# Hand the first FFN chunk's back-part low split from VectorE to GpSimd, and reorder the latent-row and chunk-2 split work in token mixing

A Trainium2 kernel in raw Bass, reviewed for correctness before it was run.

## The reference

~~~python
import math
import jax, jax.numpy as jnp
from jax import lax
import numpy as np
D_MODEL = 1024
BATCH = 1
SEQ = 256
DEPTH = 2
HEAD_DIM = 64
N_HEADS = D_MODEL // HEAD_DIM
H_DSA = N_HEADS // 2
H_FOX = N_HEADS - H_DSA
D_LATENT = D_MODEL // 8
H_IDX = 8
D_IDX = 64
TOPK_MAX = 256
Q_BLOCK = 128
D_FF = ((8 * D_MODEL // 3 + 127) // 128) * 128
N_BUCKETS = 32
MAX_DISTANCE = 128
EPS = 1e-6
NEG = -1e30
kernel_name = 'hybrid_dsa_fox_macaron'
def rms_norm(x, g):
    xf = x.astype(jnp.float32)
    y = xf * lax.rsqrt(jnp.mean(xf * xf, axis=-1, keepdims=True) + EPS)
    return (y * g.astype(jnp.float32)).astype(x.dtype)
def swiglu(x, w_gate, w_up, w_down):
    return (jax.nn.silu(x @ w_gate) * (x @ w_up)) @ w_down
def t5_bucket(dist):
    n = jnp.maximum(dist, 0)
    max_exact = N_BUCKETS // 2
    nf = jnp.maximum(n, 1).astype(jnp.float32)
    large = max_exact + (jnp.log(nf / max_exact) / math.log(MAX_DISTANCE / max_exact)
                         * (N_BUCKETS - max_exact)).astype(jnp.int32)
    large = jnp.minimum(large, N_BUCKETS - 1)
    return jnp.where(n < max_exact, n, large)
def to_blocks(a):
    b, s = a.shape[:2]
    return jnp.moveaxis(a.reshape((b, s // Q_BLOCK, Q_BLOCK) + a.shape[2:]), 1, 0)
def from_blocks(a):
    nb, b, qb = a.shape[:3]
    return jnp.moveaxis(a, 0, 1).reshape((b, nb * qb) + a.shape[3:])
def dsa_attention(q, c_kv, q_idx, k_idx, w_idx, w_uk, w_uv, rel_bias):
    b, s = q.shape[:2]
    k_sel = min(TOPK_MAX, s // 4)
    q_lat = jnp.einsum('bshd,chd->bshc', q, w_uk)
    key_pos = jnp.arange(s)
    def block(args):
        blk, ql, qi, wi = args
        t = blk * Q_BLOCK + jnp.arange(Q_BLOCK)
        rel = jnp.einsum('bqhd,bsd->bqhs', qi, k_idx).astype(jnp.float32) * (D_IDX ** -0.5)
        score = jnp.einsum('bqh,bqhs->bqs', wi.astype(jnp.float32) * (H_IDX ** -0.5), jax.nn.relu(rel))
        score = jnp.where(key_pos[None, None, :] <= t[None, :, None], score, NEG)
        _, idx = lax.top_k(score, k_sel)
        c_sel = jax.vmap(lambda cb, ib: cb[ib])(c_kv, idx)
        dist = t[None, :, None] - idx
        bias = jnp.moveaxis(rel_bias[t5_bucket(dist)], -1, 2)
        logits = (jnp.einsum('bqhc,bqkc->bqhk', ql, c_sel).astype(jnp.float32) * (HEAD_DIM ** -0.5)
                  + bias.astype(jnp.float32))
        logits = jnp.where((dist >= 0)[:, :, None, :], logits, NEG)
        p = jax.nn.softmax(logits, axis=-1).astype(c_kv.dtype)
        return jnp.einsum('bqhk,bqkc->bqhc', p, c_sel)
    nb = s // Q_BLOCK
    o_lat = from_blocks(lax.map(block, (jnp.arange(nb), to_blocks(q_lat), to_blocks(q_idx), to_blocks(w_idx))))
    return jnp.einsum('bshc,chd->bshd', o_lat, w_uv)
def fox_attention(q, k, v, log_f):
    b, s = q.shape[:2]
    cum = jnp.cumsum(log_f, axis=1)
    cum_k = jnp.moveaxis(cum, 1, 2)
    key_pos = jnp.arange(s)
    def block(args):
        blk, qb, cq = args
        t = blk * Q_BLOCK + jnp.arange(Q_BLOCK)
        logits = (jnp.einsum('bqhd,bshd->bhqs', qb, k).astype(jnp.float32) * (HEAD_DIM ** -0.5)
                  + jnp.moveaxis(cq, 1, 2)[..., None] - cum_k[:, :, None, :])
        logits = jnp.where(key_pos[None, None, None, :] <= t[None, None, :, None], logits, NEG)
        p = jax.nn.softmax(logits, axis=-1).astype(v.dtype)
        return jnp.einsum('bhqs,bshd->bqhd', p, v)
    nb = s // Q_BLOCK
    return from_blocks(lax.map(block, (jnp.arange(nb), to_blocks(q), to_blocks(cum))))
def token_mixing(h, w_in, b_forget, g_ckv, w_uk, w_uv, w_out, rel_bias):
    b, s, _ = h.shape
    sizes = [H_DSA * HEAD_DIM, D_LATENT, H_IDX * D_IDX, D_IDX, H_IDX, 3 * H_FOX * HEAD_DIM, H_FOX]
    points = []
    acc = 0
    for sz in sizes[:-1]:
        acc += sz
        points.append(acc)
    proj = h @ w_in
    q_a, c_raw, q_i, k_i, w_i, qkv_f, f_logit = jnp.split(proj, points, axis=-1)
    q_a = q_a.reshape(b, s, H_DSA, HEAD_DIM)
    c_kv = rms_norm(c_raw, g_ckv)
    q_i = q_i.reshape(b, s, H_IDX, D_IDX)
    qkv_f = qkv_f.reshape(b, s, 3, H_FOX, HEAD_DIM)
    log_f = jax.nn.log_sigmoid(f_logit.astype(jnp.float32) + b_forget.astype(jnp.float32))
    o_a = dsa_attention(q_a, c_kv, q_i, k_i, w_i, w_uk, w_uv, rel_bias)
    o_f = fox_attention(qkv_f[:, :, 0], qkv_f[:, :, 1], qkv_f[:, :, 2], log_f)
    o = jnp.concatenate([o_a.reshape(b, s, H_DSA * HEAD_DIM), o_f.reshape(b, s, H_FOX * HEAD_DIM)], axis=-1)
    return o @ w_out
def setup_inputs(seed: int = 0) -> dict:
    key = jax.random.key(seed)
    ks = jax.random.split(key, 20)
    in_width = H_DSA * HEAD_DIM + D_LATENT + H_IDX * D_IDX + D_IDX + H_IDX + 3 * H_FOX * HEAD_DIM + H_FOX
    f32 = jnp.float32
    def nrm(k, shape, fan_in):
        return jax.random.normal(k, shape, f32) * (fan_in ** -0.5)
    def gain(k, shape):
        return 1.0 + 0.05 * jax.random.normal(k, shape, f32)
    return {
        'x': jax.random.normal(ks[0], (BATCH, SEQ, D_MODEL), f32),
        'ffn1_norm': gain(ks[1], (DEPTH, D_MODEL)),
        'ffn1_gate': nrm(ks[2], (DEPTH, D_MODEL, D_FF), D_MODEL),
        'ffn1_up': nrm(ks[3], (DEPTH, D_MODEL, D_FF), D_MODEL),
        'ffn1_down': nrm(ks[4], (DEPTH, D_FF, D_MODEL), D_FF),
        'mix_norm': gain(ks[5], (DEPTH, D_MODEL)),
        'w_in': nrm(ks[6], (DEPTH, D_MODEL, in_width), D_MODEL),
        'b_forget': 2.0 + 3.0 * jax.random.uniform(ks[7], (DEPTH, H_FOX), f32),
        'ckv_norm': gain(ks[8], (DEPTH, D_LATENT)),
        'w_uk': nrm(ks[9], (DEPTH, D_LATENT, H_DSA, HEAD_DIM), D_LATENT),
        'w_uv': nrm(ks[10], (DEPTH, D_LATENT, H_DSA, HEAD_DIM), D_LATENT),
        'w_out': nrm(ks[11], (DEPTH, D_MODEL, D_MODEL), D_MODEL),
        'ffn2_norm': gain(ks[12], (DEPTH, D_MODEL)),
        'ffn2_gate': nrm(ks[13], (DEPTH, D_MODEL, D_FF), D_MODEL),
        'ffn2_up': nrm(ks[14], (DEPTH, D_MODEL, D_FF), D_MODEL),
        'ffn2_down': nrm(ks[15], (DEPTH, D_FF, D_MODEL), D_FF),
        'rel_bias': 0.5 * jax.random.normal(ks[16], (N_BUCKETS, H_DSA), f32),
        'final_norm': gain(ks[17], (D_MODEL,)),
    }
def reference(x, ffn1_norm, ffn1_gate, ffn1_up, ffn1_down, mix_norm, w_in, b_forget, ckv_norm,
              w_uk, w_uv, w_out, ffn2_norm, ffn2_gate, ffn2_up, ffn2_down, rel_bias, final_norm):
    h = x
    for l in range(DEPTH):
        h = h + 0.5 * swiglu(rms_norm(h, ffn1_norm[l]), ffn1_gate[l], ffn1_up[l], ffn1_down[l])
        h = h + token_mixing(rms_norm(h, mix_norm[l]), w_in[l], b_forget[l], ckv_norm[l],
                             w_uk[l], w_uv[l], w_out[l], rel_bias)
        h = h + 0.5 * swiglu(rms_norm(h, ffn2_norm[l]), ffn2_gate[l], ffn2_up[l], ffn2_down[l])
    return rms_norm(h, final_norm)
_drawn_inputs = setup_inputs
def setup_inputs(seed=0):
    import zlib
    import numpy as np
    out = dict(_drawn_inputs(seed))
    spreads = {}
    factors = {}
    for name, (base, spread) in spreads.items():
        noise = np.random.default_rng([zlib.crc32(name.encode()), seed]).standard_normal(out[name].shape)
        drawn = base * np.exp(spread * noise) if base else spread * noise
        out[name] = __import__('jax').numpy.asarray(drawn.astype(out[name].dtype))
    for name, factor in factors.items():
        out[name] = (out[name] * factor).astype(out[name].dtype)
    return out
~~~

## The kernel before

This version passed the check below.

Parts that the change does not touch are left out, as marked.

~~~python
from contextlib import ExitStack
import numpy as np
import concourse.bass as bass
from concourse import mybir
F32 = mybir.dt.float32
F32R = mybir.dt.float32r
BF16 = mybir.dt.bfloat16
ALU = mybir.AluOpType
ACT = mybir.ActivationFunctionType
P = 128
D = 1024
S = 256
S3 = 3 * P
DEPTH = 2
NB = S // P
KT = D // P
HD = 64
NH = 8
TOPK = S // 4
DFF = ((8 * D // 3 + P - 1) // P) * P
NF = DFF // P
NBUCKET = 32
MAXDIST = 128
EPS = 1e-6
NEG = -1e30
TAKEN = -3e38
LOWEST = -3.4e38
SCALE = HD ** -0.5
W_SCALE = NH ** -0.5
UNIT = 1024
FRONT = 2 * UNIT
CHUNK = 3 * UNIT
MIXC = 12
LC = 2 * NF + MIXC
NCHUNK = DEPTH * LC
TAB = 384
TINY = 8
KW = HD + 2 * NH
MIX_USED = [(KT * (P + KW), TINY), (FRONT, UNIT), (FRONT, UNIT), (FRONT, UNIT), (FRONT, UNIT), (FRONT, UNIT),
            (FRONT, TINY), (FRONT, UNIT), (UNIT, TINY), (FRONT, UNIT), (FRONT, UNIT), (UNIT, UNIT)]
NEXT = [(MIX_USED[0], MIX_USED[1][0]), ((FRONT, UNIT), FRONT)] * (DEPTH - 1) + [(MIX_USED[0], MIX_USED[1][0]), ((0, 0), 0)]
KI, QI, KA, QA, FX = 0, 1, 5, 9, 13
NFEAT = 21
NQI = KA - QI
NWIDE = 8
NTILE = 1 + NFEAT - QA - NWIDE
G_FFN1, G_MIX, G_FFN2, G_CKV, G_BF = 0, KT, 2 * KT, 3 * KT, 3 * KT + 1
NG = G_BF + NH
C_ID = 0
C_GN = C_ID + P
C_CM = C_GN + DEPTH * NG
C_NC = C_CM + S
C_U = C_NC + S3
NC = C_U + NB * S
C_OH = NC
def trunk(nc, x, stream, final_gain, consts, rel_bias, out, table):
    with ExitStack() as ctx:
        def sb(name, shape, dt=F32):
            return ctx.enter_context(nc.sbuf_tensor(name, shape, dt))
        def sems(names):
            return [ctx.enter_context(nc.semaphore(n)) for n in names.split()]
# ... lines 62 to 64 left out
        X = sb("X", [P, NB, D])
# ... lines 66 to 138 left out
        ps = ctx.enter_context(nc.psum_tensor("ps", [P, 8, 512], F32))
        GU = 4
        ROWS_FFN, ROWS_MIX = 2, 7
        CB = 2
        KIB = 0
        TABB = 3
        WARMB = 3
        WFB = 3
        SUM = 1
        LOGB, TURNB, PVB, FILLB, VALB = 6, 5, 4, 2, 0
        NPAIR = NH
        TILEB = 5, 4, 3, 2
# ... lines 151 to 159 left out
        hi_front, hi_back = sems("hi_front hi_back")
        w_front, w_back = sems("w_front w_back")
        front_done, back_done = sems("front_done back_done")
        x_ready, ss_out, ms_out, rstd_out, diag_out, rows_mm, rows_out = sems(
# ... lines 164 to 184 left out
        (fin_out,) = sems("fin_out")
        def chunk(l, k, i=0):
            return l * LC + i * 2 + k
        def arrivals(l, k, i=0):
# ... lines 189 to 193 left out
        def _(sp):
# ... lines 195 to 197 left out
                sp.dma_start(raw[:, 0, at], stream[0, :, at]).then_inc(lead_in[g], 16)
            def load_front(s, i):
                sp.dma_start(raw[:, s, 0:FRONT], stream[bass.ds(i * 2 + s, 1), :, 0:FRONT].rearrange(
                    "a p n -> (a p) n")).then_inc(front_in[s], 16)
            def load_back(s, i):
                sp.dma_start(raw[:, s, FRONT:CHUNK], stream[bass.ds(i * 2 + s, 1), :, FRONT:CHUNK].rearrange(
                    "a p n -> (a p) n")).then_inc(back_in[s], 16)
            def reload(i):
                for s in range(2):
                    sp.wait_ge(w_front, (i * 2 + s - 1) * 2)
                    load_front(s, i)
                    sp.wait_ge(w_back, i * 2 + s - 1)
                    load_back(s, i)
            load_front(1, 0)
            load_back(0, 0)
            load_back(1, 0)
            sp.dma_start(cst[:, C_CM:C_U], consts[:, C_CM:C_U]).then_inc(const_in, 16)
            sp.dma_start(tri_raw, consts[:, C_U:NC]).then_inc(tri_in, 16)
            reload(1)
            with sp.Fori(2, NCHUNK // 2) as i:
                reload(i)
            sp.wait_ge(fin_act, 1)
            sp.wait_ge(fin_out, 1)
            sp.dma_start(out[0, :, :], xn[:, 0, :]).then_inc(out_done, 16)
            sp.wait_ge(fin_out, 2)
            sp.dma_start(out[1, :, 0:512], xn[:, 1, 0:512]).then_inc(out_done, 16)
            sp.wait_ge(out_done, 16 * 3)
        @block.gpsimd
        def _(pool):
            nc.gpsimd.memset(mone[:], -1.0)
            nc.gpsimd.memset(mhalf[:], -0.5).then_inc(half_set, 1)
            pool.wait_ge(half_set, 1)
            def power(n):
                for b in range(NB):
                    pool.wait_ge(ms_out, n * NB + b + 1)
                    nc.gpsimd.tensor_tensor(rstd[:, b:b + 1], ms[:, b:b + 1], mhalf[:, b:b + 1],
                                            ALU.pow).then_inc(rstd_out, 1)
            def split_front(l, m, half):
                k = NF + m
                s, at = k % 2, slice(half * UNIT, (half + 1) * UNIT)
                pool.wait_ge(w_front, chunk(l, k) * 2 + half)
                pool.wait_ge(hi_front, chunk(l, k) * 2 + (half + 1))
                nc.gpsimd.tensor_tensor(wlo[:, s, at], raw[:, s, at], whi[:, s, at].bitcast(F32),
                                        ALU.subtract).then_inc(w_front, 1)
            def split_back(l, m):
                k = NF + m
                s, at = k % 2, slice(FRONT, CHUNK)
                pool.wait_ge(w_back, chunk(l, k))
                pool.wait_ge(hi_back, chunk(l, k) + 1)
                nc.gpsimd.tensor_tensor(wlo[:, s, at], raw[:, s, at], whi[:, s, at].bitcast(F32),
                                        ALU.subtract).then_inc(w_back, 1)
            def scale(l, t0, t1):
                for t in range(t0, t1):
                    pool.wait_ge(tsum_out, l * NWIDE + (t + 1))
                    nc.gpsimd.tensor_tensor(feat[:, QA + t, :], tsum[t % 4], rows[:, :], ALU.mult).then_inc(scaled_out, 1)
            def share(l, hh):
                n, s = l * 2 * NH + hh + 1, hh % 4
                pool.wait_ge(pr_out, n)
                nc.gpsimd.tensor_tensor(rinv[:, :, hh], rsum[:, :, hh], mone[:, :], ALU.pow).then_inc(rinv_out, 1)
                pool.wait_ge(rinv_out, n)
                for b, at, m in ((0, slice(0, P), P), (1, slice(P, S3), S)):
                    t = nc.gpsimd.tensor_tensor(pr[:, s, at], pr[:, s, at], rinv[:, b, hh:hh + 1].to_broadcast([P, m]),
                                                ALU.mult)
                t.then_inc(prn_out, 1)
            pool.wait_ge(rb_in, 16)
            pool.wait_ge(table_in, 16)
            nc.gpsimd.tensor_copy(rbhi, rb).then_inc(rb_set, 1)
            nc.gpsimd.tensor_copy(onehot_r, onehot).then_inc(rb_set, 1)
            pool.wait_ge(rb_set, 2)
            nc.gpsimd.tensor_tensor(rblo, rb, rbhi.bitcast(F32), ALU.subtract).then_inc(rb_set, 1)
            up = slice(UNIT, FRONT)
            pool.wait_ge(lead_in[2], 16)
            nc.gpsimd.tensor_copy(whi[:, 0, up], raw[:, 0, up]).then_inc(hi_front, 2)
            pool.wait_ge(hi_front, 2)
            pool.wait_ge(w_front, 1)
            nc.gpsimd.tensor_tensor(wlo[:, 0, up], raw[:, 0, up], whi[:, 0, up].bitcast(F32), ALU.subtract
                                    ).then_inc(w_front, 1)
            LAST = DEPTH * 3
            for l in range(DEPTH):
                power(l * 3)
                if l == 0:
                    pool.wait_ge(tri_in, 16)
                    nc.gpsimd.tensor_copy(tri[:, :, :].rearrange("p b t -> p (b t)"), tri_raw).then_inc(tri_set, 1)
                power(l * 3 + 1)
                pool.wait_ge(cms_out, l + 1)
                nc.gpsimd.tensor_tensor(crstd[:, :], cms[:, :], mhalf[:, :], ALU.pow).then_inc(crstd_out, 1)
                split_front(l, 4, 0)
                scale(l, 0, 1)
                split_front(l, 4, 1)
                scale(l, 1, 2)
                split_back(l, 4)
                scale(l, 2, 3)
                split_front(l, 5, 0)
                scale(l, 3, 4)
                split_front(l, 5, 1)
                scale(l, 4, NWIDE)
                for hh in range(2 * NH):
                    share(l, hh)
                    if hh == 1:
                        pool.wait_ge(decay_in, (l + 1) * 16)
                        pool.wait_ge(const_in, 16)
                    if hh in (1, 3):
                        nc.gpsimd.tensor_tensor(decay[:, :, (hh - 1) * P:hh * P], decay[:, :, hh // 2 * P + P:hh // 2 * P + S],
                                                cmask[:, P:S].unsqueeze(1).to_broadcast([P, NH, P]), ALU.add
                                                ).then_inc(decay_set, 1)
                power(l * 3 + 2)
            pool.wait_ge(fgain_in, 16)
            pool.wait_ge(x_ready, LAST * 2 * NB + 2)
            nc.gpsimd.tensor_tensor(xg[0], X[:, 0, 512:D], fgain[:, 512:D], ALU.mult).then_inc(xg_out[0], 1)
            power(LAST)
        @block.scalar
        def _(act):
            def split_front(l, k, i=0, used=FRONT):
                act.wait_ge(front_in[k % 2], front_arrivals(l, k, i))
                for at in (slice(0, used // 2), slice(used // 2, used)):
                    nc.scalar.copy(whi[:, k % 2, at], raw[:, k % 2, at]).then_inc(hi_front, 1)
            def split_back(l, k, i=0, used=UNIT):
                act.wait_ge(back_in[k % 2], arrivals(l, k, i))
                nc.scalar.copy(whi[:, k % 2, FRONT:FRONT + used],
                               raw[:, k % 2, FRONT:FRONT + used]).then_inc(hi_back, 1)
            def squares(n, b):
                act.wait_ge(x_ready, n * (2 * NB) + (2 * b + 2))
                nc.scalar.activation(xn[:, b, :], X[:, b, :], ACT.Square,
                                     accum_out=ss[:, b:b + 1]).then_inc(ss_out, 1)
            def norm(n, g, l, first=False):
                squares(n, 0)
                if first:
                    act.wait_ge(id_in, 16)
                for k in range(KT):
                    if k % 2 == 0:
                        act.wait_ge(xt_mm, n * (KT // 2) + (k // 2 + 1))
                    nc.scalar.mul(xhi[:, k, :], ps[:, 4 + k // 2, S * (k % 2):S * (k % 2) + S],
                                  gains_all[:, l, g + k:g + k + 1]).then_inc(xhi_out, 1)
                squares(n, 1)
                if first:
                    act.wait_ge(hi_front, 2)
                    split_front(l, 1)
            def ffn(l, phase):
                k0 = phase * (NF + MIXC)
                def step(f, i=0, back=UNIT, front=FRONT):
# ... lines 338 to 349 left out
                    if back:
                        if f > 0:
                            act.wait_ge(back_done, n)
                        split_back(l, k0 + f + 1, i, back)
                    if front:
                        act.wait_ge(front_done, n + 1)
# ... lines 356 to 373 left out
            def mix(l):
                def front(m):
                    split_front(l, NF + m, used=MIX_USED[m][0] if m < MIXC else FRONT)
                def back(m):
                    split_back(l, NF + m, used=MIX_USED[m][1] if m < MIXC else UNIT)
                def probs(hh):
                    act.wait_ge(lg_out, l * 2 * NH + hh + 1)
# ... lines 381 to 400 left out
                nc.scalar.activation(csq, ct, ACT.Square).then_inc(csq_out, 1)
                query_out(QI)
                act.wait_ge(c_mm, l + 1)
                front(2)
# ... lines 405 to 409 left out
                back(2)
                query_out(QI + 1)
                act.wait_ge(cum_mm, l + 1)
                nc.scalar.mul(ncum, ps[0:NH, SUM, 0:S], -1.0 / SCALE).then_inc(ncum_out, 1)
# ... lines 414 to 417 left out
                nc.scalar.mul(chi[:, :], cn, gains_all[:, l, G_CKV:G_CKV + 1]).then_inc(chi_out, 1)
                query_out(QI + 2)
                front(3)
                query_out(QI + 3)
                def relu_head(h):
                    act.wait_ge(idx_mm, l * NH + h + 1)
# ... lines 424 to 508 left out
            for l in range(DEPTH):
                norm(l * 3, G_FFN1, l, first=l == 0)
                if l == 0:
                    split_back(l, 0)
                ffn(l, 0)
                norm(l * 3 + 1, G_MIX, l)
# ... lines 515 to 530 left out
        def _(pe):
# ... lines 532 to 591 left out
            def front_here(l, k, i=0, half=1):
                pe.wait_ge(w_front, chunk(l, k, i) * 2 + (half + 1))
            def back_here(l, k, i=0):
                pe.wait_ge(w_back, chunk(l, k, i) + 1)
            def norm(n):
                for b in range(NB):
# ... lines 598 to 672 left out
            def mix(l):
# ... lines 674 to 676 left out
                def back(m):
                    back_here(l, NF + m)
                    return m % 2
                def tile(j, s, at, midway=None, bank=GU):
                    if QI + 2 <= j < QA:
                        pe.wait_ge(qi_out, l * NQI + (j - 2))
                    elif j >= QA + NWIDE + 2:
# ... lines 684 to 732 left out
                                         start=g == 1, stop=True, skip_group_check=True).then_inc(qk_mm, 1)
                def turn(hh):
                    pe.wait_ge(prn_out, l * 2 * NH + (hh + 1))
                    if hh:
                        pe.wait_ge(prT_out, l * 2 * NH + hh)
                    for j in range(3):
                        t = nc.tensor.transpose(ps[:, TURNB, j * P:(j + 1) * P], pr[:, hh % 4, j * P:(j + 1) * P], ident)
                    t.then_inc(tr_mm, 1)
                def attend(p):
                    pe.wait_ge(prT_out, l * 2 * NH + (2 * p + 2))
                    if p:
                        pe.wait_ge(otlo_out, l * NPAIR + p)
                    if p == NH // 2:
                        pe.wait_ge(vf_out, l * NB + NB)
                    for i in range(2):
                        v = slice((2 * p + i) * HD, (2 * p + i + 1) * HD)
                        nc.tensor.matmul(ps[i * HD:(i + 1) * HD, PVB, 0:S], val[:, 0, v], prT[:, i, 0:S],
                                         start=True, stop=False)
                    for i in range(2):
                        v = slice((2 * p + i) * HD, (2 * p + i + 1) * HD)
                        t = nc.tensor.matmul(ps[i * HD:(i + 1) * HD, PVB, P:S], val[:, 1, v], prT[:, i, S:S3],
                                             start=False, stop=True)
                    t.then_inc(pv_mm, 1)
                def token_major():
                    pe.wait_ge(wft_out, l + 1)
                    for b in range(NB):
                        t = nc.tensor.matmul(ps[:, WFB, b * 2 * NH:(b + 1) * 2 * NH], wft[:, b * P:(b + 1) * P],
                                             ident[0:KW, HD:KW], start=True, stop=True)
                    t.then_inc(wf_mm, 1)
                    pe.wait_ge(csq_out, l + 1)
                    for b in range(NB):
                        t = nc.tensor.matmul(ps[:, CB, b:b + 1], csq[:, b * P:(b + 1) * P], ones[:, 0:1].bitcast(F32),
                                             start=True, stop=True)
                    t.then_inc(css_mm, 1)
                def latent_rows():
                    pe.wait_ge(cdiag_out, l + 1)
                    spread(CB).then_inc(crows_mm, 1)
                s = front(0)
                t, u = first([(ps[:, CB, 0:S], lambda k: w(0, k * P, P)),
                              (ps[0:KW, KIB, 0:S], lambda k: w(0, KT * P + k * KW, KW))], l * (3 * KT) + KT)
                t.then_inc(c_mm, 1)
                u.then_inc(feat_mm, 1)
                tile(QI, front(1, 0), 0, lambda: spread_rows(l * 3 + 1, ROWS_MIX))
                tile(QI + 1, front(1), UNIT, token_major)
                tile(QI + 2, back(1), FRONT, latent_rows)
                pe.wait_ge(tri_set, 1)
                pe.wait_ge(logf_lo_out, l + 1)
                for b in range(NB):
                    for part in (logf_hi, logf_lo):
                        t = nc.tensor.matmul(ps[0:NH, SUM, b * P:S], part[:, b, :], tri[:, b, b * P:S],
                                             start=(b, part is logf_hi) == (0, True), stop=(b, part is logf_lo) == (1, True))
                t.then_inc(cum_mm, 1)
                s = front(2)
                tile(QI + 3, s, 0)
                def index(h2, bank):
                    pe.wait_ge(qi_out, l * NQI + (h2 + 1))
                    if h2 >= 2:
                        pe.wait_ge(relu_out, l * NH + 2 * (h2 - 1))
                    for i in range(2):
                        rows = slice(HD * i, HD * i + HD)
                        nc.tensor.matmul(ps[:, bank + i, 0:P], feat[rows, QI + h2, 0:P], feat[rows, KI, 0:P],
                                         start=True, stop=True)
                    for i in range(2):
                        rows = slice(HD * i, HD * i + HD)
                        nc.tensor.matmul(ps[:, bank + i, P:S3], feat[rows, QI + h2, P:S], feat[rows, KI, :],
                                         start=True, stop=True).then_inc(idx_mm, 1)
                pe.wait_ge(feat_out, l * NTILE + 1)
                pe.wait_ge(cn_out, l + 1)
                pe.wait_ge(z_out, l + 1)
                def key(j):
                    if j < KA + 2:
                        pe.wait_ge(qi_out, l * NQI + (j - 2))
                    else:
                        pe.wait_ge(ka_out, l * (QA - KA) + (j - KA - 1))
                    three(ps[:, GU + j % 2, 0:S], w(s, UNIT + (j - KA) * P, P), (chi[:, :], clo[:, :]),
                          True, True).then_inc(feat_mm, 1)
                index(0, 6)
                index(1, 2)
                pe.wait_ge(clo_out, l + 1)
                key(KA)
                key(KA + 1)
                pe.wait_ge(ncum_out, l + 1)
                for b in range(NB):
                    t = three(ps[:, b, :], (chi[:, b * P:(b + 1) * P], clo[:, b * P:(b + 1) * P]),
                              w(s, UNIT + 512, 512), True, True)
                t.then_inc(va_mm, 1)
                index(2, 6)
                key(KA + 2)
                key(KA + 3)
# ... lines 822 to 838 left out
                logits(0)
                tile(FX + 4, front(5), UNIT, bank=FILLB)
                tile(FX + 5, back(5), FRONT, bank=FILLB)
                logits(1)
                tile(FX + 6, front(6, 0), 0, bank=FILLB)
                turn(0)
                tile(FX + 7, front(6), UNIT, bank=FILLB)
                turn(1)
                logits(2)
# ... lines 848 to 928 left out
        def _(dve):
            def split_front(l, k, i=0, used=FRONT, halves=(0, 1)):
                for half in halves:
                    s, at = k % 2, slice(half * (used // 2), (half + 1) * (used // 2))
                    dve.wait_ge(hi_front, chunk(l, k, i) * 2 + (half + 1))
                    nc.vector.tensor_tensor(wlo[:, s, at], raw[:, s, at], whi[:, s, at].bitcast(F32),
                                            ALU.subtract).then_inc(w_front, 1)
            def split_back(l, k, i=0, used=UNIT):
                s, at = k % 2, slice(FRONT, FRONT + used)
                dve.wait_ge(hi_back, chunk(l, k, i) + 1)
                nc.vector.tensor_tensor(wlo[:, s, at], raw[:, s, at], whi[:, s, at].bitcast(F32),
                                        ALU.subtract).then_inc(w_back, 1)
            def wait_apart(sem_, value, column=0):
                dve.wait_ge(sem_, value)
                nc.vector.memset(spare[:, column:column + 1], 0.0)
            def mean(n, b):
                dve.wait_ge(ss_out, n * NB + b + 1)
                nc.vector.tensor_scalar(ms[:, b:b + 1], ss[:, b:b + 1], 1.0 / D, EPS, ALU.mult, ALU.add
                                        ).then_inc(ms_out, 1)
            def diagonal_low(r):
                for b in range(NB):
                    t = nc.vector.scalar_tensor_tensor(out=diag_lo[:, b, :], in0=ident, scalar=r[:, b:b + 1],
                                                       in1=diag_hi[:, b, :].bitcast(F32), op0=ALU.mult, op1=ALU.subtract)
                return t
            def norm(n, g, l, k, bank, first=False):
                if first:
                    for i in range(2):
                        at = slice(i * 512, (i + 1) * 512)
                        dve.wait_ge(lead_in[i], 16)
                        nc.vector.tensor_copy(whi[:, 0, at], raw[:, 0, at]).then_inc(lead_hi, 1)
                    dve.wait_ge(lead_hi, 2)
                    nc.vector.tensor_tensor(wlo[:, 0, 0:UNIT], raw[:, 0, 0:UNIT], whi[:, 0, 0:UNIT].bitcast(F32),
                                            ALU.subtract).then_inc(w_front, 1)
                for t in range(KT):
                    if t % 2 == 0:
                        dve.wait_ge(xhi_out, n * KT + (t + 2))
                    nc.vector.scalar_tensor_tensor(
                        out=xlo[:, t, :], in0=ps[:, 4 + t // 2, S * (t % 2):S * (t % 2) + S],
                        scalar=gains_all[:, l, g + t:g + t + 1], in1=xhi[:, t, :].bitcast(F32),
                        op0=ALU.mult, op1=ALU.subtract).then_inc(xlo_out, 1)
                mean(n, 0)
                if first:
                    mean(n, 1)
                    dve.wait_ge(w_front, 2)
                split_front(l, k, halves=(0,))
                if not first:
                    mean(n, 1)
                for b in range(NB):
                    dve.wait_ge(rstd_out, n * NB + b + 1)
                    t = nc.vector.tensor_scalar(diag_hi[:, b, :], ident, rstd[:, b:b + 1], None, ALU.mult)
                t.then_inc(diag_hi_out, 1)
                dve.wait_ge(diag_hi_out, n + 1)
                diagonal_low(rstd).then_inc(diag_out, 1)
                split_front(l, k, halves=(1,))
                if g == G_FFN1:
                    split_back(l, 0)
                dve.wait_ge(rows_mm, n + 1)
                nc.vector.tensor_copy(rows[:, :], ps[:, bank, 0:S]).then_inc(rows_out, 1)
                dve.wait_ge(rows_out, n + 1)
            def residual(b, j, factor):
                at = slice(j * 512, (j + 1) * 512)
                nc.vector.scalar_tensor_tensor(out=X[:, b, at], in0=ps[:, 2 * b + j, :], scalar=factor,
                                               in1=X[:, b, at], op0=ALU.mult, op1=ALU.add).then_inc(x_ready, 1)
            def ffn(l, phase):
                k0 = phase * (NF + MIXC)
                def step(f, i=0, back=UNIT, front=FRONT):
                    s, n = f % 2, l * (2 * NF) + i * 2 + (phase * NF + f)
                    dve.wait_ge(gate_mm, n + 1)
                    if f == 0:
                        nc.vector.tensor_tensor(hg[:, s, :], ps[:, 0, 0:S], rows[:, :], ALU.mult).then_inc(hg_out, 1)
                    else:
                        m, bank = l * (2 * NF - 2) + i * 2 + (phase * (NF - 1) + f), GU + 2 * s
                        dve.wait_ge(glo_out, m)
                        nc.vector.tensor_tensor(gsum[:, s, :], ps[:, bank, 0:S], glo[:, s, :], ALU.add).then_inc(gsum_out, 1)
                        dve.wait_ge(gsum_out, m)
                        nc.vector.tensor_tensor(hg[:, s, :], gsum[:, s, :], rows[:, :], ALU.mult).then_inc(hg_out, 1)
                    dve.wait_ge(hg_out, n + 1)
                    nc.vector.tensor_tensor(ur[:, s, :], hg[:, s, :], rows[:, :], ALU.mult).then_inc(ur_out, 1)
                    dve.wait_ge(sig_out, n + 1)
                    dve.wait_ge(ur_out, n + 1)
                    nc.vector.tensor_tensor(ht[:, s, :], ur[:, s, :], sig[:, s, :], ALU.mult).then_inc(ht_out, 1)
                    dve.wait_ge(front_done, n + 1)
                    if f in (0, NF - 1):
                        up = ps[:, 1 if f == 0 else GU + 2 * s + 1, 0:S]
                    else:
                        u = l * (2 * NF - 4) + i * 2 + (phase * (NF - 2) + f)
                        dve.wait_ge(ulo_out, u)
                        nc.vector.tensor_tensor(usum[:, s, :], ps[:, bank + 1, 0:S], ulo[:, s, :], ALU.add
                                                ).then_inc(usum_out, 1)
                        dve.wait_ge(usum_out, u)
                        up = usum[:, s, :]
                    dve.wait_ge(ht_out, n + 1)
                    nc.vector.tensor_tensor(hf[:, s, :], ht[:, s, :], up, ALU.mult).then_inc(h_out, 1)
                    dve.wait_ge(hhi_out, n + 1)
                    nc.vector.tensor_tensor(hlo[:, s, :], hf[:, s, :], hhi[:, s, :].bitcast(F32), ALU.subtract
                                            ).then_inc(hlo_out, 1)
                    if back:
                        split_back(l, k0 + f + 1, i, back)
                    if front:
                        split_front(l, k0 + f + 2, i, front)
# ... lines 1029 to 1041 left out
            def mix(l):
                def front(m, halves=(0, 1)):
                    split_front(l, NF + m, used=MIX_USED[m][0] if m < MIXC else FRONT, halves=halves)
                def back(m):
                    split_back(l, NF + m, used=MIX_USED[m][1] if m < MIXC else UNIT)
                def take(r0, r1):
                    ats = slice(0, P), slice(P, S3)
# ... lines 1049 to 1083 left out
                    if t >= 4:
                        dve.wait_ge(scaled_out, l * NWIDE + (t - 3))
                    dve.wait_ge(tlo_out, l * NWIDE + (t + 1))
                    nc.vector.tensor_tensor(tsum[t % 4], ps[:, TILEB[t % 4], 0:S], tlo[t % 4], ALU.add
                                            ).then_inc(tsum_out, 1)
                dve.wait_ge(const_in, 16)
                dve.wait_ge(c_mm, l + 1)
                nc.vector.tensor_tensor(ct, ps[:, CB, 0:S], rows[:, :], ALU.mult).then_inc(ct_out, 1)
                dve.wait_ge(feat_mm, l * NFEAT + KI + 1)
                nc.vector.tensor_copy(wft, ps[0:KW, KIB, 0:S]).then_inc(wft_out, 1)
                for half in (slice(0, HD), slice(HD, P)):
                    t = nc.vector.tensor_tensor(feat[half, KI, :], ps[0:HD, KIB, 0:S], rows[0:HD, :], ALU.mult)
                t.then_inc(feat_out, 1)
                back(1)
                dve.wait_ge(wf_mm, l + 1)
                for b in range(NB):
                    at = b * 2 * NH
                    nc.vector.tensor_scalar(wf[:, b, :], ps[:, WFB, at:at + NH], rstd[:, b:b + 1],
                                            rstd[:, b:b + 1], ALU.mult, ALU.mult)
                    t = nc.vector.scalar_tensor_tensor(out=zf[:, b, :], in0=ps[:, WFB, at + NH:at + 2 * NH],
                                                       scalar=rstd[:, b:b + 1], in1=gains_all[:, l, G_BF:G_BF + NH],
                                                       op0=ALU.mult, op1=ALU.add)
                t.then_inc(z_out, 1)
                dve.wait_ge(z_out, l + 1)
                nc.vector.tensor_scalar(mz[:], zf[:], 0.0, None, ALU.min)
                nc.vector.scalar_tensor_tensor(out=az[:], in0=zf[:], scalar=-1.0, in1=zf[:], op0=ALU.mult,
                                               op1=ALU.max).then_inc(az_out, 1)
                dve.wait_ge(css_mm, l + 1)
                nc.vector.tensor_scalar(cms[:, :], ps[:, CB, 0:NB], 1.0 / P, EPS, ALU.mult, ALU.add).then_inc(cms_out, 1)
                front(2, (0,))
                dve.wait_ge(crstd_out, l + 1)
                for b in range(NB):
                    t = nc.vector.tensor_scalar(diag_hi[:, b, :], ident, crstd[:, b:b + 1], None, ALU.mult)
                t.then_inc(cdiag_hi_out, 1)
                dve.wait_ge(cdiag_hi_out, l + 1)
                diagonal_low(crstd).then_inc(cdiag_out, 1)
                dve.wait_ge(lz_out, l + 1)
                nc.vector.tensor_tensor(logf[:], mz[:], lz[:], ALU.subtract).then_inc(logf_out, 1)
                dve.wait_ge(logf_out, l + 1)
                nc.vector.tensor_copy(logf_hi[:], logf[:]).then_inc(logf_hi_out, 1)
                dve.wait_ge(logf_hi_out, l + 1)
                nc.vector.tensor_tensor(logf_lo[:], logf[:], logf_hi[:].bitcast(F32), ALU.subtract
                                        ).then_inc(logf_lo_out, 1)
                front(2, (1,))
                dve.wait_ge(crows_mm, l + 1)
                nc.vector.tensor_tensor(cn, ct, ps[:, CB, 0:S], ALU.mult).then_inc(cn_out, 1)
                back(2)
                dve.wait_ge(chi_out, l + 1)
                nc.vector.scalar_tensor_tensor(out=clo[:], in0=cn, scalar=gains_all[:, l, G_CKV:G_CKV + 1],
                                               in1=chi[:].bitcast(F32), op0=ALU.mult, op1=ALU.subtract
                                               ).then_inc(clo_out, 1)
                front(3)
                for h in range(NH):
                    dve.wait_ge(relu_out, l * NH + (h + 1))
                    if h:
                        dve.wait_ge(score_out, l * NH + h)
                    for b, at, n in ((0, slice(0, P), P), (1, slice(P, S3), S)):
                        t = nc.vector.scalar_tensor_tensor(
                            out=score[:, at], in0=relu[:, h % 4, at], scalar=wf[:, b, h:h + 1],
                            in1=score[:, at] if h else cmask[:, S - n:S], op0=ALU.mult, op1=ALU.add)
                    t.then_inc(score_out, 1)
                take(0, 1)
                tile_sum(0)
                take(1, 2)
                back(3)
                tile_sum(1)
                take(2, 3)
                tile_sum(2)
                take(3, 4)
                tile_sum(3)
                take(4, 6)
                tile_sum(4)
                take(6, 7)
                tile_sum(5)
                take(7, 8)
                wait_apart(top_step, (l + 1) * (2 * NB * (TOPK // 8)))
                nc.vector.scalar_tensor_tensor(out=drop[:], in0=score[:], scalar=TAKEN, in1=noncausal,
                                               op0=ALU.not_equal, op1=ALU.max).then_inc(drop_out, 1)
                dve.wait_ge(w_back, chunk(l, NF + 5))
                back(5)
                tile_sum(6)
                dve.wait_ge(w_front, chunk(l, NF + 6) * 2)
                front(6, (0,))
                tile_sum(7)
                front(6, (1,))
                back(6)
                dve.wait_ge(bias_in, 16)
                for p in range(NPAIR + 2):
                    if p < NPAIR:
                        maxima(2 * p)
                        maxima(2 * p + 1)
# ... lines 1175 to 1225 left out
            for l in range(DEPTH):
                norm(l * 3, G_FFN1, l, 1, ROWS_FFN, first=l == 0)
                ffn(l, 0)
                norm(l * 3 + 1, G_MIX, l, NF + 1, ROWS_MIX)
# ... lines 1230 to 1276 left out
def lay_out(a):
# ... lines 1278 to 1308 left out
    gains = np.zeros((P, DEPTH, NG), f)
    for name, col in (("ffn1_norm", G_FFN1), ("mix_norm", G_MIX), ("ffn2_norm", G_FFN2)):
        gains[:, :, col:col + KT] = a[name].reshape(DEPTH, KT, P).transpose(2, 0, 1)
    gains[:, :, G_CKV] = a["ckv_norm"].T
# ... lines 1313 to 1322 left out
def kernel(**inputs):
# ... lines 1324 to 1327 left out
    args = [nc.dram_tensor(k, v.shape, F32, kind="ExternalInput").ap() for k, v in arrays.items()]
    out = nc.dram_tensor("out", (NB, P, D), F32, kind="ExternalOutput").ap()
    table = nc.dram_tensor("table", (NH, P * TAB), F32, kind="Internal").ap()
# ... lines 1331 to 1334 left out
~~~

## The change

The change takes load off VectorE at the start of each layer: the low part of chunk 0's down-projection weights is now computed on GpSimd right after the reciprocal-root step, through a `split_back` that takes the chunk number. In token mixing, TensorE runs the whole of tile `QI + 2` before spreading the latent row scales. VectorE does the back split of mix chunk 2 before it waits for those rows. The arithmetic is meant to stay the same; only the engine and the order of some work change.

~~~diff
--- before.py
+++ after.py
@@ -238,12 +238,12 @@
                 pool.wait_ge(w_front, chunk(l, k) * 2 + half)
                 pool.wait_ge(hi_front, chunk(l, k) * 2 + (half + 1))
                 nc.gpsimd.tensor_tensor(wlo[:, s, at], raw[:, s, at], whi[:, s, at].bitcast(F32),
                                         ALU.subtract).then_inc(w_front, 1)
-            def split_back(l, m):
-                k = NF + m
+            def split_back(l, k):
                 s, at = k % 2, slice(FRONT, CHUNK)
-                pool.wait_ge(w_back, chunk(l, k))
+                if chunk(l, k):
+                    pool.wait_ge(w_back, chunk(l, k))
                 pool.wait_ge(hi_back, chunk(l, k) + 1)
                 nc.gpsimd.tensor_tensor(wlo[:, s, at], raw[:, s, at], whi[:, s, at].bitcast(F32),
                                         ALU.subtract).then_inc(w_back, 1)
             def scale(l, t0, t1):
@@ -274,8 +274,9 @@
                                     ).then_inc(w_front, 1)
             LAST = DEPTH * 3
             for l in range(DEPTH):
                 power(l * 3)
+                split_back(l, 0)
                 if l == 0:
                     pool.wait_ge(tri_in, 16)
                     nc.gpsimd.tensor_copy(tri[:, :, :].rearrange("p b t -> p (b t)"), tri_raw).then_inc(tri_set, 1)
                 power(l * 3 + 1)
@@ -284,9 +285,9 @@
                 split_front(l, 4, 0)
                 scale(l, 0, 1)
                 split_front(l, 4, 1)
                 scale(l, 1, 2)
-                split_back(l, 4)
+                split_back(l, NF + 4)
                 scale(l, 2, 3)
                 split_front(l, 5, 0)
                 scale(l, 3, 4)
                 split_front(l, 5, 1)
@@ -773,9 +774,10 @@
                 t.then_inc(c_mm, 1)
                 u.then_inc(feat_mm, 1)
                 tile(QI, front(1, 0), 0, lambda: spread_rows(l * 3 + 1, ROWS_MIX))
                 tile(QI + 1, front(1), UNIT, token_major)
-                tile(QI + 2, back(1), FRONT, latent_rows)
+                tile(QI + 2, back(1), FRONT)
+                latent_rows()
                 pe.wait_ge(tri_set, 1)
                 pe.wait_ge(logf_lo_out, l + 1)
                 for b in range(NB):
                     for part in (logf_hi, logf_lo):
@@ -979,10 +981,8 @@
                 t.then_inc(diag_hi_out, 1)
                 dve.wait_ge(diag_hi_out, n + 1)
                 diagonal_low(rstd).then_inc(diag_out, 1)
                 split_front(l, k, halves=(1,))
-                if g == G_FFN1:
-                    split_back(l, 0)
                 dve.wait_ge(rows_mm, n + 1)
                 nc.vector.tensor_copy(rows[:, :], ps[:, bank, 0:S]).then_inc(rows_out, 1)
                 dve.wait_ge(rows_out, n + 1)
             def residual(b, j, factor):
@@ -1124,11 +1124,11 @@
                 dve.wait_ge(logf_hi_out, l + 1)
                 nc.vector.tensor_tensor(logf_lo[:], logf[:], logf_hi[:].bitcast(F32), ALU.subtract
                                         ).then_inc(logf_lo_out, 1)
                 front(2, (1,))
+                back(2)
                 dve.wait_ge(crows_mm, l + 1)
                 nc.vector.tensor_tensor(cn, ct, ps[:, CB, 0:S], ALU.mult).then_inc(cn_out, 1)
-                back(2)
                 dve.wait_ge(chi_out, l + 1)
                 nc.vector.scalar_tensor_tensor(out=clo[:], in0=cn, scalar=gains_all[:, l, G_CKV:G_CKV + 1],
                                                in1=chi[:].bitcast(F32), op0=ALU.mult, op1=ALU.subtract
                                                ).then_inc(clo_out, 1)
~~~

## The check

The check is the build for the chip, then a run in the instruction-level simulator with its race detector on. The run must end, and the outputs must be finite and agree with the reference within bounds. The ways it can end:

A. it passes
B. a data race: two accesses to the same memory (SBUF, PSUM or DRAM) that nothing orders, a PSUM bank conflict among them
C. a semaphore race: a wait that different increments can meet, or an increment or clear that is not ordered with a wait and can change what the wait sees
D. deadlock or hang: instructions wait on each other for ever, whether the build finds the cycle, the simulator stops, or the run times out
E. NaN or inf turns up in an output or on the way
F. wrong values: finite, but they differ from the reference by more than the check allows
G. a read of memory that was never written or still holds another tile's data, or an access out of bounds
H. the build refuses the kernel: no space, an operand or instruction that the hardware rules do not allow, or a check of the builder such as low-precision accumulation
I. the chip stops the program with an error

## The review, before the run

Sizes: NF = 22, LC = 56, so `chunk(0,0)` = 0 and `chunk(1,0)` = 56. Slots go by parity, and chunk 0 of either layer uses slot 0.

**Safe: the renamed helper.** `split_back(l, NF + 4)` gives the same k as before. `if chunk(l, k):` only skips a wait for zero.

**Safe: inputs of the moved split.** GpSimd reads `raw` and `whi` after `pool.wait_ge(hi_back, chunk(l, k) + 1)`. ScalarE raises `hi_back` only after its own wait on `back_in`, so the DMA is covered transitively. Shape, dtype and bitcast match the existing GpSimd split of NF + 4.

**Safe: reuse of `wlo` slot 0 in layer 1.** Its last reader is the down projection of chunk 54. `power(3)` waits on `ms_out`, which follows `ss_out`, `x_ready` and the residual, so TensorE has finished with it.

**Safe: progress.** In layer 0, ScalarE runs `split_back(0, 0)` after `norm`, which needs only `hi_front` 2 from GpSimd, raised before the layer loop. `tri_set` and `power(1)` come later but nothing needed earlier depends on them. In layer 1, `w_back` 56 and `hi_back` 57 come from earlier work.

**Safe: the mix reorder.** `latent_rows()` still waits on `cdiag_out`, which follows VectorE's reads of bank CB. `midway` is optional, as `tile(QI + 3, s, 0)` shows. VectorE's earlier `back(2)` needs ScalarE's `back(2)`, which stands before ScalarE's `cum_mm` wait and before `chi` uses `cn`. The few hidden lines before it look like the log-sigmoid steps, so no cycle is apparent. `back(2)` writes a region whose earlier readers are done.

**Doubtful: `w_back` now has two producers at the start of each layer.** GpSimd's increment for chunk (l,0) should take the count from c to c+1. VectorE's next increment is `split_back(l, k0 + f + 1, i, back)` in FFN step f = 0, for chunk (l,1), and should take it to c+2.

That VectorE split waits only on `hi_back >= chunk(l,1)+1`. Before it, step 0 waits on `gate_mm`, `hg_out`, `sig_out`, `ur_out`, `front_done`, `ht_out` and `hhi_out`. None of these follows GpSimd's split. ScalarE skips its `back_done` wait at f = 0 (`if f > 0:`), and chunk (l,1) was loaded needing only `w_back >= chunk(l,0)`. GpSimd's next signals, `tri_set` and the next norm's `rstd_out`, are used later.

With numbers for layer 0: if GpSimd is still subtracting chunk 0 when VectorE finishes chunk 1, `w_back` becomes 1 through VectorE. Two waits then pass on the wrong increment. TensorE's `pe.wait_ge(w_back, chunk(l, k, i) + 1)` for chunk 0 lets it read an unfinished `wlo[:, 0, FRONT:CHUNK]`. SP's `sp.wait_ge(w_back, i * 2 + s - 1)` in `reload(1)` lets chunk 2's DMA overwrite the `raw` bytes GpSimd is reading. Layer 1 repeats this at 57.

Before the change, both increments came from VectorE in program order. Elsewhere the code orders each handover explicitly: `dve.wait_ge(w_back, chunk(l, NF + 5))` before `back(5)`, `dve.wait_ge(w_front, chunk(l, NF + 6) * 2)` before `front(6, ...)`, and `dve.wait_ge(w_front, 2)` in the first norm. GpSimd orders itself after VectorE here, but nothing orders VectorE after GpSimd.

In the simulated timing GpSimd probably finishes first. A 1024-column subtract takes about 2 µs there, while VectorE's step 0 waits on several ScalarE operations. Values would then be right, and the failure would come from the race detector.

**Numerics.** It is the same fp32 subtraction on another engine, so wrong values are unlikely without the race.

The least trusted place is VectorE's first `split_back` in FFN1 of each layer, against GpSimd's `split_back(l, 0)`.

Chances: A 17%, B 8%, C 68%, D 3%, E 1%, F 1%, G 1%, H 1%, I 0%.

Forecast: C.

## The result

The version failed with a semaphore race.

~~~text
SemaphoreRace: DVE (I-4746) increments semaphore 126:w_back from 1 to 2 and is not ordered after SP (I-66)'s wait for it >= 1, which can be met by Pool (I-139) (incremented it to 1) and also by this update: on hardware the wait may pass after either.
~~~

## The repair

A later version passed the same check. Against the failing version:

~~~diff
--- before.py
+++ after.py
@@ -1016,18 +1016,20 @@
                         nc.vector.tensor_tensor(usum[:, s, :], ps[:, bank + 1, 0:S], ulo[:, s, :], ALU.add
                                                 ).then_inc(usum_out, 1)
                         dve.wait_ge(usum_out, u)
                         up = usum[:, s, :]
                     dve.wait_ge(ht_out, n + 1)
                     nc.vector.tensor_tensor(hf[:, s, :], ht[:, s, :], up, ALU.mult).then_inc(h_out, 1)
                     dve.wait_ge(hhi_out, n + 1)
                     nc.vector.tensor_tensor(hlo[:, s, :], hf[:, s, :], hhi[:, s, :].bitcast(F32), ALU.subtract
                                             ).then_inc(hlo_out, 1)
+                    if (f, phase) == (0, 0):
+                        dve.wait_ge(w_back, chunk(l, 0) + 1)
                     if back:
                         split_back(l, k0 + f + 1, i, back)
                     if front:
                         split_front(l, k0 + f + 2, i, front)
                 step(0)
                 step(1)
                 with dve.Fori(0, NF // 2 - 2) as i:
                     step(2, i)
                     step(3, i)
~~~

## Why

**The fault.** `w_back` is a plain count, and its waiters read it as "the back low parts of chunks 0 to c are done". That reading holds only if the increments come in chunk order.

Before the change, VectorE made both of the first two increments. `split_back(l, 0)` ran in `norm`, then `split_back(l, k0 + f + 1, i, back)` ran in FFN step 0, so program order kept the count honest.

The change removes `if g == G_FFN1: split_back(l, 0)` from VectorE and adds `split_back(l, 0)` to GpSimd. Chunk 0 is now counted by GpSimd and chunk 1 by VectorE. VectorE's split of chunk 1 waits only on `dve.wait_ge(hi_back, chunk(l, k, i) + 1)`, a ScalarE signal. Nothing printed between the norm and that split waits for GpSimd's chunk 0.

**How the message comes about.** SP waits for the value 1 in `reload(1)` with s = 0: `sp.wait_ge(w_back, i * 2 + s - 1)` gives 2 + 0 - 1 = 1. The loop after it starts at i = 2, where the first value is 3.

In the run, Pool raised the count to 1 and DVE raised it from 1 to 2. DVE's update could have come first and met the same wait. The tool names exactly these three parties: "can be met by Pool (I-139) (incremented it to 1) and also by this update".

If DVE came first, SP would pass and run `load_back(0, 1)`. That overwrites `raw[:, 0, FRONT:CHUNK]` while GpSimd may still be subtracting from it. TensorE's `pe.wait_ge(w_back, chunk(l, k, i) + 1)` for chunk 0 could likewise pass before that part of `wlo` is written.

**The repair.** It adds two lines in VectorE's FFN step:

`if (f, phase) == (0, 0):`
`dve.wait_ge(w_back, chunk(l, 0) + 1)`

Only GpSimd can now take the count to `chunk(l, 0) + 1`, because VectorE may not add its own increment until that value stands. When SP's wait for 1 passes, GpSimd's subtract is done. The repair does not put DVE's increment after SP's wait; it puts it after Pool's increment, so the wait can no longer be met early.

This is a cure, not a silencing, because the count regains its meaning. In layer 1, `chunk(1, 0)` is 56, so VectorE waits for 57, and SP's matching wait is at i = 29, s = 0. The guard is limited to f = 0 of phase 0, the only VectorE back split that directly follows one given to GpSimd at a layer's start. The later version passed.

**Unrelated parts.** Moving `latent_rows()` after the tile, moving `back(2)` before the `crows_mm` wait, and renaming the helper's argument all stay in the repaired version, which passed.

**Not settled.** The tool gives one report. Whether it would also have flagged TensorE's wait, or the layer 1 pair, is not shown. No wrong output is shown.

## On a chip

Harm is possible: if VectorE's increment came first, SP could overwrite weights GpSimd was still reading, or TensorE could read an unfinished low part, with no error raised by the count itself. This rests on the code, on the tool's words "on hardware the wait may pass after either", and on the Trainium skill's "Trainium Architecture — The Big Picture", which says that engines run in parallel and are ordered only through semaphores. In the simulated run GpSimd's increment came first in the reported pair, and the report shows no damaged value.

## The review in hindsight

The review was right. The deciding step was asking who raises `w_back` and in what order: "GpSimd orders itself after VectorE here, but nothing orders VectorE after GpSimd." It then put numbers to it, found SP's wait in `reload(1)` as one that could pass on the wrong increment, and expected GpSimd to finish first with only the race detector objecting. The report shows that order, Pool to 1 and DVE from 1 to 2.

It also pointed at the handovers elsewhere, such as `dve.wait_ge(w_back, chunk(l, NF + 5))` before `back(5)`, which is the form the repair takes.

One step was stated more firmly than the printed code allows. "None of these follows GpSimd's split" covers `front_done` and `gate_mm`, whose increments stand in lines left out. The tool's report bears the step out.

## What to carry to other kernels

When work that increments a counting semaphore moves to another engine, list every increment of that semaphore with its engine, and check both handovers: the new engine after the old one, and the old one after the new. A chain kept by program order on one engine is lost at that move, and where waiters read a count in between as "the work up to here is done", the next increment must again be ordered after the other engine's, for instance by an explicit wait for its count. Check the waiters on third engines too, since they are the ones that pass on the wrong increment.
